# A change to a kernel

A Trainium2 kernel in raw Bass. Each change is traced through the code before it is run; then its result is given, and at the end why.

## The inputs

From the reference program:

~~~python
D_MODEL = 1024
BATCH = 1
SEQ = 256
DEPTH = 2
N_A_LAYERS = DEPTH // 2
N_B_LAYERS = DEPTH - N_A_LAYERS
DN_ALPHA = (2 * DEPTH) ** 0.25
DN_BETA = (8 * DEPTH) ** -0.25
LN_EPS = 1e-5
SSM_EXPAND = 2
SSM_D_INNER = SSM_EXPAND * D_MODEL
SSM_HEAD_DIM = 64
SSM_HEADS = SSM_D_INNER // SSM_HEAD_DIM
SSM_GROUPS = 4
SSM_STATE = 128
SSM_CONV = 4
SSM_CHUNK = 128
SSM_CONV_DIM = SSM_D_INNER + 2 * SSM_GROUPS * SSM_STATE
SSM_IN_DIM = SSM_D_INNER + SSM_CONV_DIM + SSM_HEADS
ATTN_HEAD_DIM = 64
ATTN_GROUPS = ((128, 1, 6), (512, 4, 5), (2048, 16, 5))
ATTN_HEADS = sum(g[2] for g in ATTN_GROUPS)
ATTN_WIDTH = ATTN_HEADS * ATTN_HEAD_DIM
ATTN_BLOCK = 128
N_BUCKETS = 32
MAX_DISTANCE = 2048
MOE_GROUPS = 4
MOE_EXPERTS_PER_GROUP = 8
MOE_TOP_K = 2
MOE_D_FF = 512
kernel_name = 'yoco_ssd_dilated_attn_hmoe'
~~~

The reference program's inputs, by name, type and shape:

~~~text
x: float32 [1, 256, 1024]
ssm_in_w: float32 [1, 1024, 5152]
ssm_conv_w: float32 [1, 4, 3072]
ssm_conv_b: float32 [1, 3072]
ssm_dt_bias: float32 [1, 32]
ssm_a_log: float32 [1, 32]
ssm_d: float32 [1, 32]
ssm_norm_w: float32 [1, 2048]
ssm_out_w: float32 [1, 2048, 1024]
kv_w: float32 [1024, 2048]
attn_q_w: float32 [1, 1024, 1024]
attn_o_w: float32 [1, 1024, 1024]
rel_bias: float32 [32, 16]
moe_group_w: float32 [2, 1024, 4]
moe_group_b: float32 [2, 4]
moe_expert_w: float32 [2, 4, 1024, 8]
moe_expert_b: float32 [2, 4, 8]
moe_gate_w: float32 [2, 4, 8, 1024, 512]
moe_up_w: float32 [2, 4, 8, 1024, 512]
moe_down_w: float32 [2, 4, 8, 512, 1024]
ln_g: float32 [2, 2, 1024]
ln_b: float32 [2, 2, 1024]
~~~

## The kernel

This version passes the check below. Parts that the changes do not touch are left out, as marked.

~~~python
import numpy as np
import concourse.bass as bass
from concourse import mybir
from contextlib import ExitStack
F32 = mybir.dt.float32
F32R = mybir.dt.float32r
ALU = mybir.AluOpType
ACT = mybir.ActivationFunctionType
AX = mybir.AxisListType
P = 128
D = 1024
S = 256
TB = S // P
KD = D // P
DI = 2048
NH = 32
HD = 64
G = 4
# ... lines 19 to 21 left out
E = 32
CAP = 64
NBLK = S // CAP
CAND = E * NBLK
NITEM = 44
assert CAND == P and NITEM >= E + (2 * S - E) // CAP + 5
RING = 6
SLOT = 4096
NSPLIT = 3
C_WORK = 8251
C_HT = 3940
WARM = 6
ALPHA = 4.0 ** 0.25
EPS = 1e-5
SCALE = HD ** -0.5
J_IN = 0
J_Z = J_IN + 6
J_OUT = J_Z + 8
J_MOE0 = J_OUT + 8
# ... lines 41 to 58 left out
R_END = R_RB + 2 * RC
def program(nc, x, xT, consts, rows, in_w, out_w, kv_w, q_w, o_w, bias_pack, gate_w, up_w, down_w,
            ln_g, ln_b, out):
    ctx = ExitStack()
    with ctx:
# ... lines 64 to 84 stand in the diff
        top = [0]
        def take(n):
            v = arena[:, top[0]:top[0] + n]
            top[0] += n
            assert top[0] <= arena_words
            return v
        cst = take(C_END)
        row = take(R_END)
        h_at = top[0]
        h = take(TB * D).rearrange("p (t d) -> p t d", t=TB)
        hT_at = top[0]
        hT = take(KD * S).rearrange("p (k s) -> p k s", k=KD)
        lnw_at = top[0]
# ... lines 98 to 108 left out
        prior = take(64)
        folded = take(2 * RC)
        lnst = take(64)
        work = top[0]
        spare = work + 2 * SLOT
        xtok_f = take(TB * DI)
        xtok = xtok_f.rearrange("p (g t c) -> p g t c", g=G, t=TB)
        y_at = top[0]
# ... lines 117 to 126 left out
        conv_at = top[0]
        conv_acc = take(2 * S).rearrange("p (b s) -> p b s", b=2)
        xcm = take(2 * S).rearrange("p (b s) -> p b s", b=2)
        xdt = arena[:, conv_at:conv_at + 4 * S].rearrange("p (c x) -> p c x", c=TB)
# ... lines 131 to 133 left out
        yT_high = split_arena[:, work:work + TB * DI].rearrange("p (k s) -> p k s", s=S)
        yT_low = split_arena[:, y_at:y_at + TB * DI].rearrange("p (k s) -> p k s", s=S)
        xT_high = split_arena[:, h_at:h_at + KD * S].rearrange("p (k s) -> p k s", k=KD)
        xT_low = split_arena[:, lnw_at:lnw_at + KD * S].rearrange("p (k s) -> p k s", k=KD)
        w_split = split_arena[:, y_at:y_at + NSPLIT * 2 * D].rearrange("p (b a k c) -> p b a k c",
                                                                       b=NSPLIT, a=2, k=KD)
# ... lines 140 to 148 stand in the diff
        selT_at = top[0]
        take(S)
        yhigh_at = top[0]
        take(D)
        ylow_at = top[0]
        take(D)
        upper_at = top[0]
# ... lines 156 to 166 stand in the diff
        routing_at = top[0]
# ... lines 168 to 180 stand in the diff
        h_high = split_arena[:, upper_at:upper_at + TB * D].rearrange("p (t d) -> p t d", t=TB)
        h_low = split_arena[:, yhigh_at:yhigh_at + TB * D].rearrange("p (t d) -> p t d", t=TB)
        sorted_sel = [split_arena[:, at:at + 2 * S] for at in (first_half_at, C_DTW)]
        slot_numbers = hid
        def sorted_tile(k):
            at = lower_at + k * 512 if k < 4 else upper_at + (k - 4) * 512
            return arena[:, at:at + 512]
        def sorted_slots(half):
            tiles = arena[:, (upper_at if half else lower_at):][:, 0:4 * 512]
            return bass.AP(tensor=tiles.tensor, offset=tiles.offset, ap=[list(tiles.ap[0]), [512, 4], [1, 512 + CAP]])
        top[0] = arena_words - 4096
        bias = take(AH * S).rearrange("p (h c) -> p h c", h=AH)
        top[0] = work
        oT_at = top[0]
        take(KD * S)
        kT_at = top[0]
# ... lines 197 to 199 left out
        assert top[0] == spare
        qT_at = top[0]
        qT = take(KD * S).rearrange("p (k s) -> p k s", k=KD)
        scb = take(2 * 384).rearrange("p (b c) -> p b c", b=2)
        pT_at = top[0]
        take(3 * 768)
        pT_homes = [pT_at, pT_at + 768] * 3 + [pT_at + 2 * 768, qT_at]
        pT = [arena[:, at:at + 768].rearrange("p (b c) -> p b c", b=2) for at in pT_homes]
        am = take(12 * 32).rearrange("p (a q h) -> p a q h", a=12, q=2)
        aT_high = split_arena[:, top[0]:top[0] + KD * S].rearrange("p (k s) -> p k s", k=KD)
        take(KD * S)
        spread = arena[:, lnw_at:lnw_at + TB * D].rearrange("p (t d) -> p t d", t=TB)
        aT_low = split_arena[:, hT_at:hT_at + KD * S].rearrange("p (k s) -> p k s", k=KD)
        oT_high = split_arena[:, oT_at:oT_at + KD * S].rearrange("p (k s) -> p k s", k=KD)
        oT_low = split_arena[:, kT_at:kT_at + KD * S].rearrange("p (k s) -> p k s", k=KD)
        assert top[0] <= arena_words - 4096
        small = ctx.enter_context(nc.sbuf_tensor("small", [P, 2, NITEM + 2], mybir.dt.int32))
        idx = ctx.enter_context(nc.sbuf_tensor("idx", [P, 32], mybir.dt.uint32))
        first = ctx.enter_context(nc.sbuf_tensor("first", [P, 2, 4], mybir.dt.int32))
        starts = ctx.enter_context(nc.sbuf_tensor("starts", [P, 2, NITEM], mybir.dt.int32))
        columns = ctx.enter_context(nc.sbuf_tensor("columns", [P, 2, NITEM], mybir.dt.int32))
        decays = [arena[:, hT_at:hT_at + KD * S], dec_flat]
        def dec_view(g):
            return decays[g % 2].rearrange("p (r c i) -> p r c i", r=HG, c=TB)
        acs_rows = sq[0:NH, 0:S]
        shifted = [a.rearrange("p (k c) -> p k c", k=KD)
                   for a in (xw[:, 0:KD * RC], arena[:, product_at:product_at + KD * RC])]
        bp = dec_flat[0:32, 0:384 * 2 + AH]
# ... lines 228 to 234 stand in the diff
        x_in, c_in, r_in, h_in, b_in = (sem(n) for n in ("x_in", "c_in", "r_in", "h_in", "b_in"))
        ln_in, last_ln_in = sem("ln_in"), sem("last_ln_in")
        dve_c, pool_c = sem("dve_c"), sem("pool_c")
        dt_mm, dt_a, dt_b, dt_c, dt_dve, acs_mm, dt_ready = (sem(n) for n in (
            "dt_mm", "dt_a", "dt_b", "dt_c", "dt_dve", "acs_mm", "dt_ready"))
        x_split = sem("x_split")
        dt_parts = sem("dt_parts")
        w_high, w_low_p, w_low_v = sem("w_high"), sem("w_low_p"), sem("w_low_v")
        ch_mm, ch_seed, ch_conv, ch_silu = sem("ch_mm"), sem("ch_seed"), sem("ch_conv"), sem("ch_silu")
        cb_mm, cb_ready, btok_mm, btok_ready = sem("cb_mm"), sem("cb_ready"), sem("btok_mm"), sem("btok_ready")
        xt_mm, xt_ready = sem("xt_mm"), sem("xt_ready")
        acs_row, acs_out = sem("acs_row"), sem("acs_out")
        dec_in = [sem(f"dec_in{i}") for i in range(2)]
        dec_sub, dec_exp, dec_ready = sem("dec_sub"), sem("dec_exp"), sem("dec_ready")
        z_ready, xw_ready, xd_ready = sem("z_ready"), sem("xw_ready"), sem("xd_ready")
        st_mm, st_ready, yd_mm, yo_mm, y_gated, y_sq, y_ready = (sem(n) for n in (
            "st_mm", "st_ready", "yd_mm", "yo_mm", "y_gated", "y_sq", "y_ready"))
        yT_mm, yT_ready, yT_rest = sem("yT_mm"), sem("yT_ready"), sem("yT_rest")
        tb_mm, tb_row, tb_out, tb_in = sem("tb_mm"), sem("tb_row"), sem("tb_out"), sem("tb_in")
        var_ready, rstd_ready = sem("var_ready"), sem("rstd_ready")
        mix_mm = sem("mix_mm")
        fold_row, fold_mm = sem("fold_row"), sem("fold_mm")
        warm = sem("warm")
        h_mixed = sem("h_mixed")
        h_ready = sem("h_ready")
        h_final = [sem(f"h_final{t}") for t in range(TB)]
        xn_ready = sem("xn_ready")
        hT_mm = sem("hT_mm")
        hT_a, hT_v = sem("hT_a"), sem("hT_v")
        aT_rest = sem("aT_rest")
        out_done = sem("out_done")
        att = {n: sem("att_" + n) for n in (
            "proj", "ev_a", "ev_v", "score", "negmax", "prob", "pt", "ptc", "pv", "oc",
            "den", "root", "lse", "wexp", "o", "oT", "oTa", "oTl")}
        routing = {n: sem("route_" + n) for n in (
            "first", "logit", "gsub", "gexp", "dsub", "dexp", "mask", "rank", "active", "place", "item", "listed", "route", "sel", "gathered",
            "high", "low", "sorted_sel", "sorted", "stored_a", "stored_v")}
        moe = [routing | {n: sem(f"moe{L}_" + n) for n in (
# ... lines 273 to 275 left out
        block = ctx.enter_context(nc.Block())
        def in_order(eng, s):
            n = [0]
            def link(ins):
                n[0] += 1
                ins.then_inc(s, 1)
                eng.wait_ge(s, n[0])
# ... lines 283 to 285 left out
        def wide(j):
            return ring[:, j % RING, :].rearrange("p (k n) -> p k n", k=KD)
        def by_columns_down(j):
            return ring[:, j % RING, :].rearrange("p (c k n) -> p c k n", c=2, k=4)
        def by_tile(j):
            return ring[:, j % RING, :].rearrange("p (i k n) -> p i k n", i=4, k=KD)
        def tall(j):
            return ring[:, j % RING, :].rearrange("p (k n) -> p k n", k=4)
# ... lines 294 to 297 left out
            (kv_w, 0), (q_w, 0), (kv_w, 2), (kv_w, 1), (q_w, 1), (kv_w, 3)))]
        mid += [(J_ATT + 12 + 2 * i, tall, slab(o_w, i, 4)) for i in (0, 1)]
        def unit_buffer(u):
            kind, n = UNITS[u][:2]
            if kind == "V":
# ... lines 303 to 309 stand in the diff
            return [eng.value_load(starts[0:1, L, bass.ds(q * 2 + e, 1)], min_val=0, max_val=2 * S - 1)
                    for e in range(2)]
        def table_columns(eng, L, q):
            return [eng.value_load(columns[0:1, L, bass.ds(q * 2 + e, 1)], min_val=0, max_val=CAND) for e in range(2)]
        def slab_at(base, kind, e):
            return base + PLACE[base][kind][e]
        def scale_of(L, k):
# ... lines 317 to 322 stand in the diff
                at = eng.snap(at, min_val=0, max_val=away)
            return (reach_gate, reach_up, reach_down)[kind][:, bass.ds(at, SLOT)]
        def split_low(eng, unit, i, done):
            eng.wait_ge(w_high, i)
            unit.tensor_tensor(w_split[:, i % NSPLIT, 1], by_tile(J_IN + i // 4)[:, i % 4],
                               w_split[:, i % NSPLIT, 0], ALU.subtract).then_inc(done, 1)
        @block.sync
        def _(sp):
            first_slab = pre[0][2]
            sp.dma_start(by_tile(0)[:, 0], first_slab[:, 0]).then_inc(x_in, 16)
            sp.dma_start(hT[:, :, :], xT).then_inc(x_in, 16)
            sp.dma_start(by_tile(0)[:, 1], first_slab[:, 1]).then_inc(w_next, 16)
            def load(j, shape, src, pairs=None):
                if j >= RING:
                    n = j - RING + 1
                    sp.wait_ge(w_used, 2 * n if pairs is None else pairs * 12 + (2 * n + 1))
                sp.dma_start(shape(j), src).then_inc(w_full[j % RING], 16)
# ... lines 340 to 356 stand in the diff
                    here = slice(half * SLOT // 2, (half + 1) * SLOT // 2) if halves else slice(0, SLOT)
                    last_half = half if halves else 1
                    sp.wait_ge(w_used, (q + before) * 12 + (2 * (base - RING) + 4 * kind + 2 * last_half + e + 1))
                    fetch(L, expert, kind, ring[:, j % RING, here], w_second[j % RING] if half else w_full[j % RING], here)
            def ahead(L, base, before, q, kind, expert):
                j = slab_at(base, kind, 0)
                home = two_homes(sp, kind, q)
                sp.lower_ap_dma(home)
                sp.wait_ge(w_full[j % RING], (q + before) * 16 + 16 * (j // RING))
                fetch(L, expert, kind, home, w_full[j % RING])
            def outside_ring(L, base, before, guess):
                if L == 0:
                    sp.wait_ge(y_gated, G)
                else:
                    sp.wait_ge(att["oc"], 4)
                for kind in range(2):
                    ahead(L, base, before, 0, kind, guess[0])
            def likely_experts(L):
                sp.wait_ge(moe[L]["first"], L + 1)
                return guesses(sp, L, 3)
            def load_moe(L, base, before, guess):
                slots = sorted((slab_at(base, kind, e), kind, e) for kind in range(3) for e in range(2))
                for n, (j, kind, e) in enumerate(slots):
                    if L == 1 and n == 2:
                        outside_ring(L, base, before, guess)
                    sp.wait_ge(w_used, before * 12 + 2 * (j - RING + 1))
                    if e == 0 and kind < 2:
                        ahead(L, base, before, 1, kind, guess[2])
                    else:
                        home = ring[:, j % RING, :] if e else two_homes(sp, kind, 0)
# ... lines 387 to 415 stand in the diff
            for j, shape, src in pre:
                if j == pre[-1][0]:
                    guess = likely_experts(0)
                    outside_ring(0, J_MOE0, 0, guess)
                if j:
                    load(j, shape, src)
                else:
                    sp.dma_start(cst[:, :], consts).then_inc(c_in, 16)
                    sp.dma_start(by_tile(0)[:, 2:4], src[:, 2:4]).then_inc(w_full[0], 16)
            pairs0 = load_moe(0, J_MOE0, 0, guess)
            for n, (j, shape, src) in enumerate(mid):
                load(j, shape, src, pairs0)
                if n == 1:
                    sp.wait_ge(tb_out, 16)
                    for b in range(4):
                        skewed = bass.AP(tensor=toeplitz_rows.tensor, offset=toeplitz_rows.offset + P - 1 - b,
                                         ap=[[380, P // 4], [P // 4 * 384, AH], [1, S]])
                        sp.dma_start(bias[bass.ds(b, P // 4, 4), :, :], skewed).then_inc(tb_in, 16)
            load_moe(1, J_MOE1, pairs0, likely_experts(1))
            for t in range(TB):
                sp.wait_ge(h_final[t], 1)
                sp.dma_start(out[0, t * P:(t + 1) * P, :], h[:, t, :]).then_inc(out_done, 16)
            sp.wait_ge(out_done, 16 * TB)
        def filled(eng, j, pairs=None):
            n = 16 * (j // RING + 1)
            eng.wait_ge(w_full[j % RING], n if pairs is None else pairs * 16 + n)
        def consumed(eng, base, q, before, n):
            eng.wait_ge(w_used, (q if before is None else before + q) * 12 + (2 * base + n))
        CH = SLOT // 4
        def high_chunk(act, j, c, pairs=None):
            if c == 0:
                filled(act, j, pairs)
                n = 2 * (j + 1 - RING + 1) + (4 if j == J_ATT else 0)
                act.wait_ge(w_used, n if pairs is None else pairs * 12 + n)
            nc.scalar.activation(split_ring[:, (j + 1) % RING, c * CH:(c + 1) * CH],
                                 ring[:, j % RING, c * CH:(c + 1) * CH], ACT.Copy).then_inc(w_full[(j + 1) % RING], 4)
        def low_chunk(eng, unit, done, j, c, pairs=None):
            n = 16 * ((j + 1) // RING) + 4 * (c + 1)
            eng.wait_ge(w_full[(j + 1) % RING], n if pairs is None else pairs * 16 + n)
            here = slice(c * CH, (c + 1) * CH)
            unit.tensor_tensor(split_ring[:, j % RING, here], ring[:, j % RING, here],
                               split_ring[:, (j + 1) % RING, here], ALU.subtract).then_inc(done, 1)
        def high_low(j, k_tiles):
            return [split_ring[:, jj % RING, :].rearrange("p (k n) -> p k n", k=k_tiles) for jj in (j + 1, j)]
# ... lines 460 to 466 left out
        def _(pe):
# ... lines 468 to 475 left out
            def channel_tile(i):
# ... lines 477 to 482 left out
                else:
                    high, low = w_split[:, i % NSPLIT, 0], w_split[:, i % NSPLIT, 1]
                    for n, (w, a) in enumerate(((high, xT_high), (high, xT_low), (low, xT_high))):
# ... lines 486 to 494 left out
                        for k in range(KD):
                            last = mm(bank[i % 2][:, 0:S], w[:, k, :], a[:, k, :], start=n == 0 and k == 0,
                                      stop=n == 2 and k == KD - 1)
                            if i % 4 == 3 and n == 0 and k == 0:
                                last.then_inc(w_used, 2)
# ... lines 500 to 508 left out
            for i in range(8):
                channel_tile(i)
                if i == 0:
                    pe.wait_ge(c_in, 16)
                    for k in range(KD):
                        rows = slice(32 * (k % 4), 32 * (k % 4) + 32)
# ... lines 515 to 582 left out
            for g in range(G):
# ... lines 584 to 586 left out
                last.then_inc(w_used, 4)
# ... lines 588 to 608 left out
            def out_block(i, tiles, halves=(0, 1)):
# ... lines 610 to 614 left out
                for t in tiles:
                    for n, (a, w) in enumerate(((yT_high, w_high_), (yT_high, w_low_), (yT_low, w_high_))):
                        for c in halves:
# ... lines 618 to 621 left out
            for i in range(12):
                last = out_block(i, range(TB))
                if i % 4 == 3:
                    last.then_inc(w_used, 4)
# ... lines 626 to 632 left out
            def router_logits(L, t):
                first_bank = t_bank(2 * L) + 2 * t
                for half in range(2):
                    pe.wait_ge(hT_a, 8 * L + 2 * t + half + 1)
                    for k in range(4 * half, 4 * half + 4):
# ... lines 638 to 640 left out
                last.then_inc(moe[L]["logit"], 1)
            def turn_mixed(L, t, half):
                pe.wait_ge(h_mixed, 2 * TB * L + 2 * t + half + 1)
                for k in range(4 * half, 4 * half + 4):
                    b = bank[t_bank(2 * L) + 2 * t + half]
                    last = nc.tensor.transpose(b[:, (k % 4) * P:(k % 4 + 1) * P], h[:, t, k * P:(k + 1) * P], ident)
                    if L == 0 and t == 0 and k == 0:
                        last.then_inc(w_used, 4)
                last.then_inc(hT_mm, 1)
            def turn_and_route(L):
                for t in range(TB):
                    for half in range(2):
                        turn_mixed(L, t, half)
# ... lines 654 to 658 left out
            def keep_clock(n, b):
                for i in range(n):
                    last = mm(bank[b][:, :], ident, cst[:, C_ID:C_ID + 512], start=True, stop=True)
                    if i == 0:
                        first = last
                return first
# ... lines 665 to 673 left out
            def gather(L, half):
                m = moe[L]
                pe.wait_ge(m["sel"], L + 1)
                for k in range(4):
                    for t in range(TB):
                        d = (4 * half + k) * P
                        last = mm(bank[half][:, k * P:(k + 1) * P], h[:, t, d:d + P], sel[:, t, :],
                                  start=t == 0, stop=t == TB - 1)
                last.then_inc(m["gathered"], 1)
            def sort_tokens(L, tiles):
                m = moe[L]
                pe.wait_ge(m["sorted_sel"], L + 1)
                pe.wait_ge(m["low"], 2 * L + 2)
                for n in tiles:
# ... lines 688 to 692 left out
                    for t in range(TB):
                        for part in (h_high, h_low):
                            last = mm(bank[n % 3][:, :], part[:, t, k * P:(k + 1) * P], sorted_sel[t],
                                      start=t == 0 and part is h_high, stop=t == TB - 1 and part is h_low)
                    last.then_inc(m["sorted"], 1)
            def second_half(L, kind, which):
                return 16 * {(0, 0, "first"): 1, (0, 1, "first"): 1, (0, 0, "last"): 2, (0, 1, "last"): 2, (0, 2, "last"): 1,
                             (1, 0, "first"): 2, (1, 1, "first"): 3, (1, 0, "last"): 3, (1, 1, "last"): 4,
                             (1, 2, "last"): 3}[L, kind, which]
            def expert_in(L, base, q, before, kind, out_bank, halves, between=None):
                home = two_homes(pe, kind, q)
                for k in range(KD):
                    if between:
                        between(k)
                    for e in range(2):
# ... lines 708 to 715 stand in the diff
                        last = mm(bank[out_bank][64 * e:64 * e + 64, :], exT[:, k, 64 * e:64 * e + 64], w,
                                  start=k == 0, stop=k == KD - 1)
                        if k % 4 == 3:
                            last.then_inc(w_used, 1)
            def gate(L, base, q, before, halves=None, between=None):
                def second_rows(k):
                    if between:
                        between(k)
                    if k == KD // 2:
                        pe.wait_ge(moe[L]["exT_v"], q + 1)
                pe.wait_ge(moe[L]["exT_a"], q + 1)
                expert_in(L, base, q, before, 0, 2, halves, second_rows)
            def up(L, base, q, before, halves=None):
                expert_in(L, base, q, before, 1, 3, halves)
            def expert_pair(L, base, q, before, following, halves=None, sort=False):
                m = moe[L]
# ... lines 732 to 748 left out
                def combine(c):
# ... lines 750 to 753 left out
                    cc = slice(c * 512, (c + 1) * 512)
# ... lines 755 to 758 left out
                home = two_homes(pe, 2, q)
                for c in range(2):
                    for k in range(4):
                        for e in range(2):
                            j = slab_at(base, 2, e)
                            if k == 0 and c == 0:
                                filled(pe, j, q if before is None else before + q)
                            elif k == 0 and not following and e:
                                pe.wait_ge(w_second[j % RING], second_half(L, 2, "last"))
                            at = (c * 4 + k) * 512
                            w = by_columns_down(j)[:, c, k, :] if e else home[:, at:at + 512]
                            last = mm(bank[5 + c][64 * e:64 * e + 64, :], hidT[:, k, 64 * e:64 * e + 64], w,
                                      start=k == 0, stop=k == 3)
                            if k == 3:
                                last.then_inc(w_used, 1)
# ... lines 774 to 778 left out
                if following:
                    gate(L, base, q + 1, before, halves)
                    combine(0)
                combine(1)
                if following:
                    up(L, base, q + 1, before, halves)
            def experts(L, base, before):
                m = moe[L]
                keep_clock(5, 6)
                pe.wait_ge(m["mask"], L + 1)
                mask = rt[:, 0:TB * E].rearrange("p (t e) -> p t e", t=TB)
                b = bank[4]
                mm(b[:, 0:E], stri, mask[:, 0, :], start=True, stop=True)
                mm(b[:, E:2 * E], stri, mask[:, 1, :], start=True, stop=False)
                mm(b[:, E:2 * E], ones, mask[:, 0, :], start=False, stop=True).then_inc(m["rank"], 1)
                for i in range(NBLK):
                    for t in range(TB):
                        last = mm(bank[6][i * E:(i + 1) * E, 0:1], mask[:, t, :], ones[:, 0:1],
                                  start=t == 0, stop=t == TB - 1)
                last.then_inc(m["rank"], 1)
                keep_clock(1, 7)
# ... lines 800 to 806 stand in the diff
                gather(L, 1)
                def lists(k):
                    if k == 2:
                        pe.wait_ge(m["item"], 2 * L + 1)
                        mm(bank[5][0:1, 64:64 + NITEM], cst[:, C_EXP:C_EXP + 1], is_item, start=True, stop=True)
                        mm(bank[5][0:1, 128:128 + NITEM], ones[:, 0:1], is_item, start=True, stop=True)
                        mm(bank[5][0:1, 256:256 + NITEM], cst[:, C_NEXT:C_NEXT + 1], is_item, start=True, stop=True)
                        pe.wait_ge(m["item"], 2 * L + 2)
                        mm(bank[5][0:1, 192:192 + NITEM], place_of[:, 1:2], is_item, start=True,
                           stop=True).then_inc(m["listed"], 1)
                gate(L, base, 0, before, between=lists)
# ... lines 818 to 824 stand in the diff
                expert_pair(L, base, one_less, before, True, "last")
                expert_pair(L, base, further, before, False)
                return further + 1
            turn_and_route(0)
            pairs0 = experts(0, J_MOE0, None)
# ... lines 830 to 832 left out
            def project(u, products=(0, 1, 2)):
                kind, n, j, first, last_use = UNITS[u]
# ... lines 835 to 837 left out
                for n3 in products:
                    w, a = ((w_high_, aT_high), (w_low_, aT_high), (w_high_, aT_low))[n3]
                    for k in range(KD):
                        if u == 0 and n3 == 2 and k == 0:
                            pe.wait_ge(aT_rest, 4)
                        if first and n3 == 0 and k % 2 == 0:
# ... lines 844 to 853 left out
                if last_use:
                    pe.drain().then_inc(w_used, 4)
# ... lines 856 to 858 left out
            def scores(m):
# ... lines 860 to 862 left out
                for i in range(2):
                    r = slice(HD * i, HD * i + HD)
                    mm(bank[4 + i][:, 0:P], qT[r, m, 0:P], kT[r, m, 0:P], start=True, stop=True)
                for i in range(2):
                    r = slice(HD * i, HD * i + HD)
                    mm(bank[4 + i][:, P:P + S], qT[r, m, P:S], kT[r, m, :], start=True,
                       stop=True).then_inc(att["score"], 1)
            def turn(n):
# ... lines 871 to 877 left out
            def values(m):
# ... lines 879 to 883 left out
                for i in range(2):
                    at = (2 * m + i) * HD
                    mm(b[HD * i:HD * i + HD, c:c + S], v[:, 0, at:at + HD], p[:, i, 0:S], start=True, stop=False,
                       skip_group_check=True)
                for i in range(2):
                    at = (2 * m + i) * HD
                    mm(b[HD * i:HD * i + HD, c + P:c + S], v[:, 1, at:at + HD], p[:, i, S:S + P], start=False,
# ... lines 891 to 904 left out
            for kind, n in ATT_ORDER[2:]:
# ... lines 906 to 909 left out
                elif kind == "turn":
                    turn(2 * n)
                    turn(2 * n + 1)
# ... lines 913 to 917 left out
            def o_block(k, tiles, halves=(0, 1)):
# ... lines 919 to 924 left out
                for t in tiles:
                    for n, (a, w) in enumerate(((oT_high, w_high_), (oT_high, w_low_), (oT_low, w_high_))):
                        for c in halves:
# ... lines 928 to 936 left out
            pe.drain().then_inc(w_used, 4)
# ... lines 938 to 942 left out
            pe.drain().then_inc(w_used, 4)
# ... lines 944 to 946 left out
        def _(pool):
# ... lines 948 to 997 left out
            def sort_inputs(L):
                m = moe[L]
                pool.wait_ge(moe[L]["route"], L + 1)
# ... lines 1001 to 1005 left out
            for n in range(4):
                st = lnst
                if n == 1:
                    pool.wait_ge(moe[0]["route"], 1)
# ... lines 1010 to 1030 left out
        def _(act):
# ... lines 1032 to 1140 left out
            for g in range(G):
                for c in range(4):
                    high_chunk(act, J_Z + 2 * (g + 1), c)
                act.wait_ge(w_used, 2 * (J_Z + 2 * g + 2))
# ... lines 1145 to 1173 left out
            def copy_turned(L, t, half):
                act.wait_ge(hT_mm, 8 * L + 2 * t + half + 1)
                A(hT[:, 4 * half:4 * half + 4, t * P:(t + 1) * P],
                  bank[t_bank(2 * L) + 2 * t + half][:, :].rearrange("p (k s) -> p k s", k=4), ACT.Copy).then_inc(hT_a, 1)
# ... lines 1178 to 1193 left out
            def take_exT(L, base, q, before):
                at = slot_starts(act, L, q + 1)
# ... lines 1196 to 1198 left out
                last.then_inc(moe[L]["exT_a"], 1)
# ... lines 1200 to 1240 left out
            def experts(L, base, before):
# ... lines 1242 to 1246 left out
                A(rt[:, 72:74], rt[:, 72:74], ACT.Exp).then_inc(m["dexp"], 1)
# ... lines 1248 to 1250 left out
                act.wait_ge(m["route"], L + 1)
                further = further_pairs(act, L)
# ... lines 1253 to 1327 left out
        def _(dve):
# ... lines 1329 to 1362 left out
            def likely_pair(L):
                c = R_RB + L * RC
                score, best = prior[:, 0:E], prior[:, E:E + 8]
                at, same = prior_at, prior_same
# ... lines 1367 to 1373 left out
            def likely_second(L):
                at, same = prior_at, prior_same
# ... lines 1376 to 1379 left out
            def likely_third(L):
                at, same = prior_at, prior_same
# ... lines 1382 to 1386 left out
            def likely_numbers(L):
                at, same = prior_at, prior_same
# ... lines 1389 to 1394 left out
                V.tensor_copy(first[:, L, 0:3], at[:, 0:3]).then_inc(moe[L]["first"], 1)
# ... lines 1396 to 1493 left out
            def column_sums(st, src, t, c):
                at = (t * 2 + c) * 6
# ... lines 1496 to 1506 left out
            def mix_norm(n, mix, st):
                if n:
                    dve.wait_ge(h_ready, 1)
                for t in range(TB):
                    for c in range(2):
                        turn = (n // 2 * TB + t) * 2 + c + 1
                        dve.wait_ge(mix_mm, turn)
# ... lines 1514 to 1516 left out
                        dve.wait_ge(h_mixed, turn)
# ... lines 1518 to 1533 left out
            def residual(L, t):
                if t == 0:
                    dve.wait_ge(moe[L]["low"], 2 * L + 2)
                    dve.wait_ge(moe[L]["gathered"], 2 * L + 2)
# ... lines 1538 to 1542 left out
                else:
                    last.then_inc(moe[L]["added"], 1)
                    dve.wait_ge(moe[L]["added"], 1)
# ... lines 1546 to 1562 left out
            def select_slots(m, q, at):
# ... lines 1564 to 1569 left out
                for e in range(2):
                    last = V.tensor_tensor(selg.rearrange("p t (e c) -> p t e c", e=2)[:, :, e, :], sc[:, :, e, :],
                                           tables[:, 1, :, bass.ds(at[e], 1)].to_broadcast([P, TB, CAP]), ALU.mult)
                last.then_inc(m["slot_sel"], 1)
            def copy_exT(L):
                m = moe[L]
                dve.wait_ge(m["gathered"], 2 * L + 2)
                for k in range(4, KD):
                    gain, shift = scale_of(L, k)
                    last = V.tensor_scalar(exT[:, k, :], bank[1][:, (k - 4) * P:(k - 3) * P], gain, shift,
                                           ALU.mult, ALU.add)
                last.then_inc(m["exT_v"], 1)
            def take_exT(L, base, q, before, at):
                consumed(dve, base, q, before, 8)
                for e in range(2):
                    last = V.tensor_copy(exT[:, 4:8, e * CAP:(e + 1) * CAP],
                                         sorted_slots(1)[:, :, bass.ds(at[e], CAP)])
                last.then_inc(moe[L]["exT_v"], 1)
            def store_sorted(L, n):
                m = moe[L]
# ... lines 1590 to 1593 left out
            def sort_selection(L):
                m = moe[L]
                group = before_group.unsqueeze(1).to_broadcast([P, TB, E])
                dve.wait_ge(m["place"], 2 * L + 2)
                link(V.tensor_copy(before_group, bank[4][:, 96:96 + E]))
                link(V.tensor_tensor(slot_of, group, mask, ALU.mult))
                link(V.tensor_tensor(slot_of, slot_of, gt, ALU.add))
# ... lines 1601 to 1612 left out
            def expert_pair(L, base, q, before, following, sort=False):
                m = moe[L]
                if following:
                    columns_at, at = table_columns(dve, L, q + 1), slot_starts(dve, L, q + 1)
# ... lines 1617 to 1629 left out
                if following and not sort:
                    take_exT(L, base, q, before, at)
                if following:
                    select_slots(m, q + 1, columns_at)
                if sort:
# ... lines 1635 to 1642 left out
                    take_exT(L, base, q, before, at)
                def rest(c):
                    cc = slice(c * 512, (c + 1) * 512)
# ... lines 1646 to 1671 left out
            r3 = lambda a, n: rt[:, a:a + 2 * n].rearrange("p (t e) -> p t e", t=TB)
            mask = r3(0, E)
            ge = r3(64, 4)
            dd = rt[:, 72:74].rearrange("p (t e) -> p t e", t=TB)
            lg = r3(80, RC)
            gtop = r3(160, 8)
            goh = r3(176, 4)
            gval = r3(192, 1)
            sl = r3(200, 8)
            etop = r3(216, 8)
            oh0 = r3(248, 8)
# ... lines 1683 to 1691 stand in the diff
                dve.wait_ge(rstd_ready, G + 2 * TB * L + t + 1)
                link(V.scalar_tensor_tensor(lg[:, t, :], less_sums[L], lnst[:, 24 + 2 * t:25 + 2 * t], logit_place(L, t),
                                            ALU.mult, ALU.add))
                link(V.scalar_tensor_tensor(lg[:, t, :], lg[:, t, :], lnst[:, 28 + t:29 + t],
                                            folded[:, L * RC:(L + 1) * RC], ALU.mult, ALU.add))
                link(V.max(gtop[:, t, :], lg[:, t, 0:8]))
                link(V.max_index(ix[:, t, :], gtop[:, t, :], lg[:, t, 0:8]))
            def group_scores(t):
                link(V.scalar_tensor_tensor(goh[:, t, :], ix[:, t, 0:1].to_broadcast([P, 4]), 1.0, iota[:, 0:4],
                                            ALU.add, ALU.is_equal))
                link(V.tensor_tensor(tmp[:, t, :, :], lg[:, t, 8:RC].rearrange("p (g e) -> p g e", g=G),
                                     goh[:, t, :].unsqueeze(2).to_broadcast([P, G, 8]), ALU.mult))
                link(V.tensor_reduce(sl[:, t, :], tmp[:, t, :, :].rearrange("p g e -> p e g"), AX.X, ALU.add))
# ... lines 1705 to 1707 left out
            def experts(L, base, before, guess):
                m = moe[L]
                T = V.tensor_tensor
                V.memset(cnt[:, 9:10], 0.0).then_inc(m["hid"], 1)
# ... lines 1712 to 1722 left out
                normalise(2 * L, h, lnst, 1)
                dve.wait_ge(m["rank"], 2 * L + 1)
                link(V.scalar_tensor_tensor(gt, bank[4][:, 0:2 * E].rearrange("p (t e) -> p t e", t=TB), 1.0, mask,
                                            ALU.add, ALU.mult))
                for i, e in enumerate(guess):
# ... lines 1728 to 1734 stand in the diff
                V.memset(tables[:, :, :, 0:1], 0.0)
                for b in range(NBLK):
                    V.tensor_scalar(tables[:, 0, :, 1 + b * E:1 + (b + 1) * E], gt, -1.0 * CAP * b, None, ALU.add)
                dve.wait_ge(m["gexp"], L + 1)
                link(V.tensor_reduce(gval, ge, AX.X, ALU.add))
# ... lines 1740 to 1747 left out
                for b in range(NBLK):
                    T(tables[:, 1, :, 1 + b * E:1 + (b + 1) * E].rearrange("p t (g e) -> p t g e", g=G),
# ... lines 1750 to 1752 left out
                link(V.scalar_tensor_tensor(cnt[:, 0:1], bank[5][:, 0:1], 4.0, active, ALU.add, ALU.mult))
                link(T(cnt[:, 1:2], cnt[:, 0:1], first_at[:, L:L + 1], ALU.add))
                T(is_item, iota[:, 0:NITEM], cnt[:, 1:2].to_broadcast([P, NITEM]), ALU.is_equal).then_inc(m["item"], 1)
                dve.wait_ge(m["place"], 2 * L + 2)
                link(T(slot_of[:, 0, :], bank[4][:, 96:96 + E], cst[:, C_SUM4:C_SUM4 + E], ALU.mult))
# ... lines 1758 to 1771 stand in the diff
                select_slots(m, 0, [e + 1 for e in guess])
                sort_selection(L)
                residual(L, 0)
                expert_pair(L, base, 0, before, True, True)
                if L == 0:
# ... lines 1777 to 1779 left out
                with dve.Fori(1, further) as q:
                    expert_pair(L, base, q, before, True)
                expert_pair(L, base, further, before, False)
                return further + 1
            dve.wait_ge(h_in, 16)
            dve.wait_ge(moe[0]["first"], 1)
# ... lines 1786 to 1794 left out
                V.tensor_copy(unit_buffer(u), bank[u % 2][:, 0:512 if UNITS[u][0] == "V" else S]
                              ).then_inc(att["ev_v"], 1)
# ... lines 1797 to 1849 left out
            def oT_rest(i):
                dve.wait_ge(att["oTa"], i + 1)
                two = slice(2 * i, 2 * i + 2)
# ... lines 1853 to 1870 left out
            dve.wait_ge(moe[1]["first"], 2)
# ... lines 1872 to 1878 left out
UNITS = [("K", i, J_ATT, i == 0, i == 3) for i in range(4)]
# ... lines 1880 to 1933 left out
        np.eye(P, dtype=f), (k[:, None] <= k[None]).astype(f), (k[:, None] < k[None]).astype(f),
# ... lines 1935 to 1962 left out
~~~

## The check

Each version is built for the chip and then run in the instruction-level simulator with its race detector on. The run must end, and the outputs must be finite and agree with the reference within bounds. A version can fail by a data race, a semaphore race, a deadlock, NaN or inf, wrong values, a read of memory that it has not written, or a refusal by the build. The simulator fills memory that was never written with NaN and refuses most reads of bytes that still belong to an earlier tile. The race detector takes semaphore waits and drains, with what follows from them, as order. Queue order serves between TensorE's matmuls and transposes, except in the row-tile case below; on another engine it does not order a compute instruction's write after an earlier compute instruction's read, whatever the distance. It also counts as data races, when nothing orders them, two engines on one PSUM bank and 32-partition quadrant, reads included; two matmuls from different row tiles of one tiling mode into one bank and quadrant; and two Pool instructions in which different Q7 cores both read or both write the same 16 partitions, the cores being counted from each operand's start partition. A wait on an engine's compute instruction covers its earlier compute instructions. Most reads of SBUF or PSUM bytes last written under another tensor's name are refused, padding included.

## Change 1, to the kernel above

~~~diff
--- before.py
+++ after.py
@@ -64,21 +64,26 @@
         def sem(name):
             return ctx.enter_context(nc.semaphore(name))
         arena_words = 28400
+        third_gate = 32160 - SLOT
         with nc.sbuf_tensor("two_slots", [P, 2, SLOT], F32):
             with nc.sbuf_tensor("reach_down", [P, 4 * SLOT + C_HT + SLOT], F32) as reach_down:
                 pass
         with nc.sbuf_tensor("four_slots", [P, 4, SLOT], F32):
-            with nc.sbuf_tensor("reach_gate", [P, 4 * SLOT + C_WORK + SLOT], F32) as reach_gate:
+            with nc.sbuf_tensor("reach_gate", [P, 2 * SLOT + third_gate + SLOT], F32) as reach_gate:
                 pass
         with nc.sbuf_tensor("five_slots", [P, 5, SLOT], F32):
             with nc.sbuf_tensor("reach_up", [P, 4 * SLOT + C_WORK + SLOT], F32) as reach_up:
                 pass
         with nc.sbuf_tensor("split_ring", [P, RING, SLOT], F32R) as split_ring:
             pass
+        with nc.sbuf_tensor("below_tokens", [P, RING * SLOT + C_WORK + 4 * P], F32):
+            with nc.sbuf_tensor("pair_tokens", [P, KD, P], F32) as pair_tokens:
+                pass
         ring = ctx.enter_context(nc.sbuf_tensor("ring", [P, RING, SLOT], F32))
         with nc.sbuf_tensor("split_arena", [P, arena_words], F32R) as split_arena:
             pass
         arena = ctx.enter_context(nc.sbuf_tensor("arena", [P, arena_words], F32))
+        ctx.enter_context(nc.sbuf_tensor("behind_arena", [P, third_gate + SLOT - arena_words], F32))
         decay_rows = nc.dram_tensor("decay_rows", (NH, S), F32).ap()
         toeplitz_rows = nc.dram_tensor("toeplitz_rows", (AH, P // 4, 384), F32).ap()
         bank = [ctx.enter_context(nc.psum_tensor(f"bank{i}", [P, 512], F32)) for i in range(8)]
@@ -140,9 +145,12 @@
         top[0] = work
         sel = take(TB * P).rearrange("p (t c) -> p t c", t=TB)
         selg = take(TB * P).rearrange("p (t c) -> p t c", t=TB)
-        exT = take(KD * P).rearrange("p (k c) -> p k c", k=KD)
+        assert top[0] == C_WORK + 4 * P
+        take(KD * P)
+        exT = pair_tokens
         silu_g = take(512)
         hid = take(512)
+        hidT_at = top[0]
         hidT = take(512).rearrange("p (k c) -> p k c", k=4)
         selc = take(TB * P).rearrange("p (t c) -> p t c", t=TB)
         slot_gate = take(2)
@@ -156,11 +164,13 @@
         take(TB * D)
         product_at = top[0]
         take(2 * TB * NITEM)
-        counts = take(P)
+        counts = arena[:, hidT_at:hidT_at + P]
         before_group = take(NH)
         place_of = take(2)
         slot_of = take(TB * E).rearrange("p (t e) -> p t e", t=TB)
         slot_pair = take(2 * TB).rearrange("p (a t) -> p a t", a=2)
+        is_item = take(NITEM)
+        rt2 = take(140)
         assert top[0] <= spare
         yacc = h
         top[0] = spare + 2 * SLOT
@@ -168,13 +178,12 @@
         tables = take(2 * TB * (CAND + 1)).rearrange("p (a t c) -> p a t c", a=2, t=TB)
         first_half_at = top[0]
         take(2 * S)
-        is_item = take(NITEM)
-        rt = take(480)
+        rt = take(286)
         lower_at = top[0]
         take(TB * D + CAP)
         moe_top = top[0]
         last_lnw = arena[:, lower_at:lower_at + 2 * D].rearrange("p (a d) -> p a d", a=2)
-        assert work == C_WORK and hT_at == C_HT and lnw_at == C_HT + SLOT // 2 and moe_top <= arena_words
+        assert work == C_WORK and hT_at == C_HT and lnw_at == C_HT + SLOT // 2 and moe_top <= third_gate
         selT = split_arena[:, selT_at:selT_at + S]
         y_high = split_arena[:, yhigh_at:yhigh_at + D]
         y_low = split_arena[:, ylow_at:ylow_at + D]
@@ -228,7 +237,6 @@
         trow = dec_flat[0:AH, 1024:1024 + 384]
         w_full = [sem(f"w_full{i}") for i in range(RING)]
         w_second = {i: sem(f"w_second{i}") for i in (0, 1, 3)}
-        w_ahead = sem("w_ahead")
         piece_low = sem("piece_low")
         w_used = sem("w_used")
         w_next = sem("w_next")
@@ -303,7 +311,7 @@
                 return v[:, n % 2, (n // 2) * 512:(n // 2 + 1) * 512]
             return (kT if kind == "K" else qT)[:, n, :]
         def further_pairs(eng, L):
-            return eng.value_load(small[0:1, L, NITEM:NITEM + 1], min_val=5, max_val=NITEM // 2 - 3)
+            return eng.value_load(small[0:1, L, NITEM:NITEM + 1], min_val=7, max_val=NITEM // 2 - 3)
         def guesses(eng, L, n):
             return [eng.value_load(first[0:1, L, i:i + 1], min_val=0, max_val=E - 1) for i in range(n)]
         def slot_starts(eng, L, q):
@@ -317,6 +325,12 @@
             gain, shift = C_LNG + 2 * L * KD + k, C_LNB + 2 * L * KD + k
             return cst[:, gain:gain + 1], cst[:, shift:shift + 1]
         def two_homes(eng, kind, q):
+            if kind == 0:
+                turn, outside = (q * 2 + 1) % 3, 4 * SLOT + C_WORK
+                at = ((turn + 1) // 2) * outside + (turn // 2) * (2 * SLOT + third_gate - outside)
+                if not isinstance(q, int):
+                    at = eng.snap(at, min_val=0, max_val=2 * SLOT + third_gate)
+                return reach_gate[:, bass.ds(at, SLOT)]
             away = 4 * SLOT + C_HT if kind == 2 else 4 * SLOT + C_WORK
             at = ((q if kind == 2 else q + 1) & 1) * away
             if not isinstance(q, int):
@@ -340,17 +354,6 @@
             def fetch(L, expert, kind, home, done, here=slice(0, SLOT)):
                 w = (gate_w, up_w, down_w)[kind]
                 sp.dma_start(home, w[L, bass.ds(expert, 1), :, here].rearrange("e p x -> p (e x)")).then_inc(done, 16)
-            def first_halves(L, base, before, kind, second, next_first):
-                j, ahead_j = slab_at(base, kind, 1), slab_at(base, kind, 0)
-                other = two_homes(sp, kind, 2)
-                for half in range(2):
-                    here = slice(half * SLOT // 2, (half + 1) * SLOT // 2)
-                    sp.wait_ge(w_used, before * 12 + (12 + 2 * (base - RING) + 4 * kind + 2 * half + 2))
-                    fetch(L, second, kind, ring[:, j % RING, here], w_second[j % RING] if half else w_full[j % RING], here)
-                    if half:
-                        sp.wait_ge(w_full[ahead_j % RING], before * 16 + (32 + 16 * (ahead_j // RING)))
-                    fetch(L, next_first, kind, other[:, here],
-                          w_full[ahead_j % RING] if half else w_ahead, here)
             def slab_of_pair(L, base, before, q, kind, e, expert, halves=False):
                 j = slab_at(base, kind, e)
                 for half in range(2 if halves else 1):
@@ -387,29 +390,36 @@
                         fetch(L, guess[e], kind, home, w_full[j % RING])
                 sp.wait_ge(moe[L]["logit"], TB * (L + 1))
                 ahead(L, base, before, 1, 2, guess[2])
-                sp.wait_ge(moe[L]["route"], L + 1)
-                further = further_pairs(sp, L)
                 def expert(i):
                     return sp.value_load(small[0:1, L, i], min_val=0, max_val=E - 1)
-                def rest_of_pair(q, second, next_first=None, edge=None):
+                def pair_ahead(q, second, next_first, gate_first, edge=None):
                     for kind in range(3):
-                        if edge == "first" and kind < 2:
-                            first_halves(L, base, before, kind, second, next_first)
-                            continue
+                        slab_of_pair(L, base, before, q, kind, 1, second, halves=edge == "first" and kind < 2)
+                        if kind:
+                            ahead(L, base, before, q + 1, kind, next_first)
+                        else:
+                            ahead(L, base, before, q + 2, kind, gate_first)
+                def second_of_pair(q, second):
+                    for kind in range(3):
                         slab_of_pair(L, base, before, q, kind, 1, second)
-                        if next_first is not None:
-                            ahead(L, base, before, q + 1, kind, next_first)
                 def whole_pair(q, edge=None):
                     both = [expert(bass.ds(q * 2 + i, 1)) for i in range(2)]
                     for kind in range(3):
-                        ahead(L, base, before, q, kind, both[0])
+                        if kind or edge != "gate held":
+                            ahead(L, base, before, q, kind, both[0])
                         slab_of_pair(L, base, before, q, kind, 1, both[1], halves=edge == "last")
+                sp.wait_ge(moe[L]["listed"], 2 * L + 2)
+                fifth = expert(slice(4, 5))
+                ahead(L, base, before, 2, 0, fifth)
+                pair_ahead(1, expert(slice(3, 4)), fifth, expert(slice(6, 7)), "first")
+                sp.wait_ge(moe[L]["route"], L + 1)
+                further = further_pairs(sp, L)
                 turning = further * 2 // 3
-                rest_of_pair(1, expert(slice(3, 4)), expert(slice(4, 5)), "first")
                 with sp.Fori(1, turning - 1) as p:
-                    rest_of_pair(p + 1, expert(bass.ds(p * 2 + 3, 1)), expert(bass.ds(p * 2 + 4, 1)))
-                rest_of_pair(turning, expert(bass.ds(turning * 2 + 1, 1)))
-                with sp.Fori(turning, further - 1) as p:
+                    pair_ahead(p + 1, *[expert(bass.ds(p * 2 + i, 1)) for i in (3, 4, 6)])
+                second_of_pair(turning, expert(bass.ds(turning * 2 + 1, 1)))
+                whole_pair(turning + 1, "gate held")
+                with sp.Fori(turning + 1, further - 1) as p:
                     whole_pair(p + 1)
                 whole_pair(further, "last")
                 return further + (before + 1)
@@ -708,8 +718,6 @@
                         j = slab_at(base, kind, e)
                         if k == 0:
                             filled(pe, j, q if before is None else before + q)
-                            if kind == 0 and not e and not isinstance(q, int):
-                                pe.wait_ge(w_ahead, 32 * (L + 1))
                         if k == KD // 2 and halves and e:
                             pe.wait_ge(w_second[j % RING], second_half(L, kind, halves))
                         w = wide(j)[:, k, :] if e else home[:, k * 512:(k + 1) * 512]
@@ -800,7 +808,7 @@
                 pe.wait_ge(xn_ready, 4 * L + TB)
                 gather(L, 0)
                 pe.wait_ge(m["active"], 2 * L + 1)
-                active = rt[:, 380:381]
+                active = rt2[:, 74:75]
                 mm(bank[5][:, 0:1], stri, active, start=True, stop=True).then_inc(m["place"], 1)
                 pe.wait_ge(m["active"], 2 * L + 2)
                 mm(bank[4][:, 96:96 + E], counts, stri[:, 0:E], start=True, stop=True).then_inc(m["place"], 1)
@@ -818,7 +826,7 @@
                 up(L, base, 0, before)
                 pe.wait_ge(m["route"], L + 1)
                 further = further_pairs(pe, L)
-                one_less = pe.value_load(small[0:1, L, NITEM + 1:NITEM + 2], min_val=4, max_val=NITEM // 2 - 4)
+                one_less = pe.value_load(small[0:1, L, NITEM + 1:NITEM + 2], min_val=6, max_val=NITEM // 2 - 4)
                 expert_pair(L, base, 0, before, True, "first", True)
                 with pe.Fori(1, one_less) as q:
                     expert_pair(L, base, q, before, True)
@@ -1683,9 +1691,9 @@
             oh1 = r3(264, 8)
             pr = r3(280, 2)
             rr = r3(284, 1)
-            gt = r3(300, E)
-            cnt = rt[:, 370:380]
-            tmp = rt[:, 400:464].rearrange("p (t g e) -> p t g e", t=TB, g=G)
+            gt = rt2[:, 0:2 * E].rearrange("p (t e) -> p t e", t=TB)
+            cnt = rt2[:, 64:74]
+            tmp = rt2[:, 75:139].rearrange("p (t g e) -> p t g e", t=TB, g=G)
             ix = idx[:, 0:16].rearrange("p (t e) -> p t e", t=TB)
             def best_group(L, t):
                 dve.wait_ge(moe[L]["logit"], TB * L + t + 1)
@@ -1728,7 +1736,7 @@
                     ins = T(sel[:, :, i * CAP:(i + 1) * CAP], iota.unsqueeze(1).to_broadcast([P, TB, CAP]),
                             gt[:, :, bass.ds(e, 1)].to_broadcast([P, TB, CAP]), ALU.is_equal)
                 ins.then_inc(m["sel"], 1)
-                active = rt[:, 380:381]
+                active = rt2[:, 74:75]
                 dve.wait_ge(m["rank"], 2 * L + 2)
                 T(active, bank[6][:, 0:1], threshold[:, L:L + 1], ALU.is_gt).then_inc(m["active"], 1)
                 V.tensor_copy(counts, bank[6][:, 0:1].to_broadcast([P, P])).then_inc(m["active"], 1)
@@ -1758,14 +1766,15 @@
                 link(V.tensor_reduce(place_of[:, 0:1], slot_of[:, 0, :], AX.X, ALU.add))
                 T(place_of[:, 1:2], place_of[:, 0:1], cst[:, C_THR:C_THR + 1], ALU.add).then_inc(m["item"], 1)
                 copy_exT(L)
-                dve.wait_ge(m["listed"], L + 1)
-                link(V.tensor_copy(small[0:1, L, 0:NITEM], bank[5][0:1, 64:64 + NITEM]))
+                dve.wait_ge(m["listed"], 2 * L + 1)
+                V.tensor_copy(small[0:1, L, 0:NITEM], bank[5][0:1, 64:64 + NITEM]).then_inc(m["listed"], 1)
                 link(V.tensor_copy(columns[0:1, L, :], bank[5][0:1, 256:256 + NITEM]))
                 link(V.tensor_scalar(starts[0:1, L, :], bank[5][0:1, 192:192 + NITEM], -0.5, 0.0, ALU.add, ALU.max))
                 taken = bank[5][0:1, 130:128 + NITEM].rearrange("p (i two) -> p i two", two=2)
                 link(V.tensor_reduce(cnt[0:1, 5:6], taken[:, :, 0], AX.X, ALU.add))
-                link(V.tensor_scalar(small[0:1, L, NITEM:NITEM + 1], cnt[0:1, 5:6], 5.0, None, ALU.max))
-                link(V.tensor_scalar(small[0:1, L, NITEM + 1:NITEM + 2], cnt[0:1, 5:6], -1.0, 4.0, ALU.add, ALU.max))
+                link(V.tensor_scalar(small[0:1, L, NITEM:NITEM + 1], cnt[0:1, 5:6], 7.0, None, ALU.max))
+                link(V.tensor_scalar(small[0:1, L, NITEM + 1:NITEM + 2], cnt[0:1, 5:6], -1.0, 6.0, ALU.add, ALU.max))
+                dve.wait_ge(m["listed"], 2 * L + 2)
                 V.tensor_copy(cnt[:, 6:7], cnt[:, 0:1]).then_inc(m["route"], 1)
                 dve.wait_ge(m["route"], L + 1)
                 further = further_pairs(dve, L)
~~~

### Trace

1. The diff, in order.
 - `third_gate = 32160 - SLOT` = 28064. `reach_gate` now ends there plus a slot; `pair_tokens` and `behind_arena` (3760 words) are new.
 - `exT` becomes `pair_tokens`; `hidT_at` is added.
 - `counts` moves onto `hidT`; `is_item` and the new `rt2` (140) go below `spare`.
 - `rt` shrinks from 480 to 286; the bound on `moe_top` becomes `third_gate`.
 - `w_ahead` goes, with its two kinds of increment and its PE wait.
 - `further_pairs` has minimum 7, `one_less` minimum 6.
 - `two_homes` rotates the gate over three homes.
 - `first_halves` is replaced by `pair_ahead`; SP starts on `listed` rather than `route`.
 - `gt`, `cnt`, `active`, `tmp` move to `rt2`; `listed` gets a second increment, from Vector.

2. Space. Before: ring 24576 + arena 28400 = 52976 words, 211904 bytes. The printed small tensors are `small` 368, `idx` 128, `first` 32, `starts` 352, `columns` 352, or 1232 bytes, total 213136. That is above 208 KiB (212992), yet this version passes, so the 16 KiB scratch is not wholly charged here. After: 24576 + 32160 = 56736 words, 226944 bytes, plus 1232 = 228176, against 224 KiB = 229376. It fits, if no left-out line allocates more.

3. Do the aliases hit the intended addresses? `reach_gate` starts at ring slot 4. Offset 0 is slot 4; `4 * SLOT + C_WORK` is arena 16443, `spare`; `2 * SLOT + third_gate` is arena 28064. Its end is arena 32160, the end of `behind_arena`. `pair_tokens` starts at arena C_WORK + 512 = 8763, and `assert top[0] == C_WORK + 4 * P` agrees. Both printed Vector fills of rows 4 to 7 write `exT` under the new name, and PE reads that name.

4. Lower layout, from work 8251: sel 256, selg 256, exT 1024, silu_g 512, hid 512, hidT 512, selc 256, slot_gate 2 make 3330. selT 256, yhigh 1024, ylow 1024, upper 2048, product 176 make 7858. before_group 32, place_of 2, slot_of 64, slot_pair 4, is_item 44 make 8004. `rt2` takes arena 16255 to 16395, below 16443. Upper: 24635 + 516 + 512 + 286 + 2112 = 28061, within 28064. The last printed `rt` view is rr, 284 to 286. In `rt2`, gt is 0-64, cnt 64-74, active 74, tmp 75-139. No overlap.

5. Gate rotation. q=0 gives turn 1 (`spare`), q=1 turn 0 (slot 4), q=2 turn 2 (third), q=3 turn 1. Is `spare` free when pair 3's gate is fetched? `pair_ahead(1, ...)` first fetches the second gate slab of pair 1. Its last wait is `w_used` >= 2*base + 4 without earlier pairs, which is pair 0's four gate increments. In the middle, pair q+2 takes the home of q-1 after that pair's gate is consumed. PE order is gate, up, down, next gate, so the totals mean what is needed.

6. Are fetches counted in order without `w_ahead`? `ahead` waits for `(q + before) * 16 + 16 * (j // RING)`, so each gate has landed before the next one increments. PE's `filled` then has one meaning. The split second slabs still put the second half on `w_second`, at the thresholds +2 and +4 used before.

7. Trips at further=7: turning=4. Pair 1, then p=1,2 (pairs 2,3, gates up to 5), `second_of_pair(4)`, pair 5 with its gate held, p=5 (pair 6), then pair 7. All gates are fetched once. At further=19, turning=12: gates to 13 ahead, 14 to 18 in the loop, then 19. Item index 39 is below 44. The up and down homes by parity are released by the preceding slab waits.

8. `listed`: PE makes it 2L+1, Vector copies the experts and makes it 2L+2. SP waits for the second, Vector for both. For L=1 these are 3 and 4. The chain is ordered, and `small` is written before SP loads it. The third home covers arena 28064-28400, part of `bias`. In L=1 attention is over before `listed`. After L=0 the bias DMA follows the second mid load, whose wait is past the last pair's gate.

9. `counts` on `hidT` is arena 10811 to 10939. It is written after rank, when the projection is over, and read by PE before `place`. Vector waits for `place` before pair 0. Harmless.

10. What else lives at 16255-16395? The work area is `xtok_f` (4096 words) and then the area at `y_at` = 12347, up to 16443. `yT_low` is 4096 words at `y_at`, so it covers all of `rt2`. Its channel tile 15 is 16187 to 16443. PE's `out_block` reads it as `(yT_low, w_high_)`. `tmp`, `gt` and `active` are first written after `logit` or `rank`, which follow the projection, so these are closed.

11. `cnt[:, 9:10]` is different. `experts` begins with `V.memset(cnt[:, 9:10], 0.0).then_inc(m["hid"], 1)`, before anything else. The address is 16255 + 73 = 16328, column 141 of tile 15 of `yT_low`. The old place was in `rt`, above `spare + 2 * SLOT`, outside `yT_low`. What orders the memset after the projection's reads? Just before the call region stand `dve.wait_ge(h_in, 16)` and `dve.wait_ge(moe[0]["first"], 1)`: the first concerns an input load, the second Vector's own increment. Neither covers PE.

12. The wait that would cover it is `dve.wait_ge(mix_mm, turn)` in `mix_norm`. The call of `mix_norm` is left out. It is either before `experts` (lines 1786 on) or in lines 1712 to 1722, after the memset. The matching `normalise(2 * L, h, lnst, 1)` stands inside `experts`, just after those lines, which points to the inside without proving it. In that case the memset runs while PE is still in `out_block`, and a Vector write meets PE reads of the same word with no wait between.

13. For L=1 the same word lies in `o_raw`. Vector has waited on `oTa` by `oT_rest`, and that follows `o_copy` and `scaled`, which write and read `o_raw`, so this layer is ordered.

14. Weighing. The new gate rotation and counts hold on the printed lines. The riskiest new access is the early memset of `cnt[:, 9:10]`, now on bytes of `yT_low`, with no printed wait on `mix_mm` ahead of it. If the left-out call comes first, the version passes; otherwise a data race on layer 0 is met first, ahead of any wrong value. The forecast leans to the race, with real doubt because the deciding call is unseen.

Verdict before the run: it fails with a data race (chance of passing: 47 in 100).

### Result

The version failed with a data race.

~~~text
RaceCondition: Single-core race (core 0)
READ(pair_tokens) without proper synchronization with prior op WRITE(arena) which is Activation instruction #253, but this READ is only synchronized with Activation instructions through #252.
Prior Instruction I-6322 : ACT Activation wait:S[moe0_hid]>=1 out=[dt.float32@arena_set+9787:[[28400, 128], [1, 512]]] in=[dt.float32@bank2_set:[[512, 128], [1, 512]], 0, 1, 0] func=ActivationFunctionType.Silu  update:S[moe0_silu]++1
Current Instruction I-2917 :  PE Matmult out=[dt.float32@bank3_set+32768:[[512, 64], [1, 512]]] in=[dt.float32@ring_set+7680:[[24576, 128], [1, 512]], dt.float32@pair_tokens_set+960:[[1024, 128], [1, 64]]] start_tensor_calc=False stop_tensor_calc=True tile_size=(128, 64) tile_position=(0, 64)  update:S[w_used]++1
~~~

## Trying a fix

The prior instruction, Activation I-6322, writes 512 words of `silu_g` from arena 9787. The current one, PE I-2917, reads 64 words of `pair_tokens` from 960, the last gate rows of the second expert. By the code's arithmetic `exT` is arena 8763 to 9787, so the two should only touch. But `below_tokens` has 24576 + 8251 + 512 = 33339 words, 3 more than a multiple of 8. SBUF allocations are padded to 32 bytes, so `pair_tokens` really starts at 33344, arena 8768, and ends at 9792: five words inside `silu_g`. The `below_tokens` line set this off, and the assert compares only unpadded numbers. One repair is to put the reserved words on the padded address. Five words before `take(KD * P)` do that and keep `pair_tokens`. The other new allocations start on multiples of 8 words: `reach_gate` at slot 4, `behind_arena` after 28400.

~~~diff
--- before.py
+++ after.py
@@ -77,5 +77,5 @@
         with nc.sbuf_tensor("split_ring", [P, RING, SLOT], F32R) as split_ring:
             pass
-        with nc.sbuf_tensor("below_tokens", [P, RING * SLOT + C_WORK + 4 * P], F32):
+        with nc.sbuf_tensor("below_tokens", [P, RING * SLOT + C_WORK + 4 * P + 5], F32):
             with nc.sbuf_tensor("pair_tokens", [P, KD, P], F32) as pair_tokens:
                 pass
@@ -146,5 +146,7 @@
         sel = take(TB * P).rearrange("p (t c) -> p t c", t=TB)
         selg = take(TB * P).rearrange("p (t c) -> p t c", t=TB)
-        assert top[0] == C_WORK + 4 * P
+        take(5)
+        assert top[0] == C_WORK + 4 * P + 5
+        assert (RING * SLOT + top[0]) % 8 == 0
         take(KD * P)
         exT = pair_tokens
~~~

`below_tokens` becomes 33344 words, so `pair_tokens` and the reserved words coincide at arena 8768 to 9792, and `silu_g` starts at 9792. The later lower views move by five words; `rt2` ends at 16400, below `spare` at 16443, and total SBUF stays the same. The risks are a left-out line that counts on an old address, a shifted view touching a neighbour of another phase, and a fault in the new gate rotation that this race hid. Chance of passing: 75 in 100.

The patched version passed the check.

The run confirms that separating the bytes ends this race; the patched version was not run on a chip. It is a cure, adds no waits and costs five unused words. "The last gate rows" is false: bank3 is the up projection's output, and the 64 words are the second expert's token columns at k=7, which that projection reads. The runs do not settle the boundary, which the try gives as 32 bytes: 8768 also fits 64, and a boundary of 16 bytes would have put the start at 8764 and shared one word rather than five. No other printed place needs mending.

## Why change 1 failed

An alias starts where the allocator's rounding puts it. The message and the passing run bear this out, since the unpadded ranges only touch; the size of the boundary, and with it the count of five words, rests on the try's 32 bytes. Before the change `exT` was taken from the arena itself, so its end and `silu_g` met exactly. A chip could be harmed too (not run): the Trainium skill's architecture overview calls unsynchronised access to the same memory a real hazard, and Silu values could replace the second expert's last five token columns at k=7.

The trace in hindsight. The forecast of a data race was right, but for a wrong cause. Step 3 is false: "`pair_tokens` starts at arena C_WORK + 512 = 8763". The assert it leans on tests only the arena's counter, not where the allocator puts the tensor. Step 4 takes `exT` at the arena's place, so the shared words stay unseen.

Steps 11, 12 and 14 suspected `V.memset(cnt[:, 9:10], 0.0)`. Step 12 admitted that it rested on left-out lines. The patched version keeps that memset, five words higher at 16333, still inside `yT_low`, and passes with the race detector on, so the doubt is settled for the simulator. The gate rotation is also unchanged in the patched version.

To carry over. When a view inside a larger tensor becomes a separately allocated alias behind a padding tensor, compute the padding in bytes, round it up to the allocator's boundary, and reserve the alias's words at that rounded address; a padding that is already a multiple of the boundary is the simplest way. An assert on the arena's own counter does not prove the alias's address, so check its real end against the next buffer.
